# A change to a kernel

A Trainium2 kernel in Tile. Each change is traced through the code before it is run; then its result is given, and at the end why.

## The inputs

From the reference program:

~~~python
D_MODEL = 1024
BATCH = 1
SEQ = 512
DEPTH = 1
HEAD_DIM = 64
ROPE_THETA = 500000.0
ROT_DIM = HEAD_DIM // 4
Q_BLOCK = 128
NEG_INF = -1e30
DIFF_HEADS = 4
DIFF_QK_DIM = HEAD_DIM
DIFF_V_DIM = 2 * HEAD_DIM
MLA_HEADS = 8
MLA_Q_RANK = 384
MLA_KV_RANK = 256
MLA_NOPE_DIM = 64
MLA_ROPE_DIM = 32
MLA_V_DIM = 64
DIL_PATTERNS = ((128, 1), (512, 4), (2048, 16))
DIL_GROUPS = len(DIL_PATTERNS)
DIL_HEADS = 4
DIL_QK_DIM = HEAD_DIM
DIL_V_DIM = 2 * HEAD_DIM
BRANCH_A = DIFF_HEADS * DIFF_V_DIM
BRANCH_B = MLA_HEADS * MLA_V_DIM
BRANCH_C = DIL_HEADS * DIL_V_DIM
N_BRANCHES = 3
IN_SIZES = (DIFF_HEADS * 2 * DIFF_QK_DIM, DIFF_HEADS * 2 * DIFF_QK_DIM, DIFF_HEADS * DIFF_V_DIM,
            MLA_Q_RANK, MLA_KV_RANK, MLA_ROPE_DIM,
            DIL_GROUPS * DIL_HEADS * DIL_QK_DIM, DIL_GROUPS * DIL_HEADS * DIL_QK_DIM,
            DIL_GROUPS * DIL_HEADS * DIL_V_DIM,
            N_BRANCHES * D_MODEL)
IN_WIDTH = int(sum(IN_SIZES))
N_EXPERTS = 16
TOP_K = 2
~~~

The reference program's inputs, by name, type and shape:

~~~text
x: float32 [1, 512, 1024]
positions: int32 [1, 512]
ln_in_g: float32 [1024]
ln_in_b: float32 [1024]
w_in: float32 [1, 1024, 8352]
b_gate: float32 [1, 3072]
lam_q1: float32 [1, 64]
lam_k1: float32 [1, 64]
lam_q2: float32 [1, 64]
lam_k2: float32 [1, 64]
diff_norm_g: float32 [1, 128]
mla_q_norm_g: float32 [1, 384]
mla_kv_norm_g: float32 [1, 256]
w_mla_qb: float32 [1, 384, 768]
w_mla_kvb: float32 [1, 256, 1024]
w_branch_a: float32 [1, 512, 1024]
w_branch_b: float32 [1, 512, 1024]
w_branch_c: float32 [1, 512, 1024]
w_out: float32 [1, 1024, 1024]
ln1_g: float32 [1, 1024]
ln1_b: float32 [1, 1024]
router_w: float32 [1024, 16]
router_bias: float32 [16]
w_exp_gate: float32 [1, 16, 1024, 256]
w_exp_up: float32 [1, 16, 1024, 256]
w_exp_down: float32 [1, 16, 256, 1024]
w_sh_gate: float32 [1, 1024, 256]
w_sh_up: float32 [1, 1024, 256]
w_sh_down: float32 [1, 256, 1024]
ln2_g: float32 [1, 1024]
ln2_b: float32 [1, 1024]
~~~

## The kernel

This version passes the check below. Parts that the changes do not touch are left out, as marked.

~~~python
import math
from contextlib import ExitStack
import concourse.bass as bass
import concourse.tile as tile
from concourse import mybir
from concourse._compat import with_exitstack
import concourse._compat as _compat
def _warn_once_fixed(msg, *args, **kwargs):
    pass
_compat.warn_once_per_call_stack = _warn_once_fixed
_compat.log.warn_once_per_call_stack = _warn_once_fixed
try:
    import concourse.bass as _b
    _b.log.warn_once_per_call_stack = _warn_once_fixed
except Exception:
    pass
F32 = mybir.dt.float32
FR = mybir.dt.float32r
BF = mybir.dt.bfloat16
I32 = mybir.dt.int32
AF = mybir.ActivationFunctionType
OP = mybir.AluOpType
AX = mybir.AxisListType
PSUM = bass.MemoryType.PSUM
DRAM = bass.MemoryType.DRAM
D = 1024
S = 512
NT = 4
KB = 8
NE = 16
NL = 2
CAP = 128
ALPHA = 2.0 ** 0.25
LAM_INIT = 0.8 - 0.6 * math.exp(-0.0)
WCH = 2048
NEG = -1e30
THETA = 500000.0
PLAN = "P0 P1 S0 A0 P2 S2 A1 P3 P4 S3 A2 P5 S5 A3 L0 L1 L2 N T Q0 H0 H1 Q1 H2 H3 Q2 H4 H5 Q3 H6 H7 P6 P7 S6 P8 S7 P9 C0 P10 S9 P11 S10 P12 C1 P13 S12 P14 S13 P15 C2 P16 S15 P17 S16 C3"
ORDER = ("u0 m u1 P20 P21 P30 a0 A0 P22 g0 P31 a1 A1 P23 g1 P32 T0 a2 A2 P33 b g2 a3 T1 A3 R0 M0 g3 R1 c T2 s0 N0 R2 f0 s1 T3 M1 R3 r N1 M2 f1 "
         "h0 N2 k o0 M3 i0 f2 h1 o1 N3 i1 S10 X f3 h2 S11 h3")
AFTER = {0: "o2 i2", 2: "D0", 4: "D1", 6: "D2", 8: "D3"}
class Recorder:
    def __init__(self, engine, ops):
        self.engine, self.ops = engine, ops
    def __getattr__(self, name):
        return lambda *a, **k: self.ops.append(lambda: getattr(self.engine, name)(*a, **k))
class Body:
    def __init__(self, ctx, tc, a, stop=None, dbg=None, cap=CAP):
        self.ctx, self.tc, self.nc, self.a = ctx, tc, tc.nc, a
        self.stop, self.dbg, self.cap = stop, dbg or {}, cap
        self.alt = 0
    def dump(self, name, ap):
        if name in self.dbg:
            self.nc.sync.dma_start(self.dbg[name], ap)
    def recip_sqrt(self, pool, v, eps, n):
        steps = self.recip_sqrt_steps(pool, v, eps, n)
        while True:
            try:
                next(steps)
            except StopIteration as r:
                return r.value
    def recip_sqrt_steps(self, pool, v, eps, n):
        nc = self.nc
        ve = pool.tile([128, n], F32, name="rs_v", bufs=4)
        y = pool.tile([128, n], F32, name="rs_y", bufs=4)
        t = pool.tile([128, n], F32, name="rs_t", bufs=4)
# ... lines 67 to 77 left out
        return y
    def mm3(self, out, lh, ll, rh, rl, start, stop):
        nc = self.nc
        nc.tensor.matmul(out, lh, rh, start=start, stop=False)
        nc.tensor.matmul(out, lh, rl, start=False, stop=False)
        nc.tensor.matmul(out, ll, rh, start=False, stop=stop)
    def slot_tile(self, kind):
        n = self.wn[kind]
        self.wn[kind] = (n + 1) % sum(b[kind] for _, *b in self.wps)
        for pool, *b in self.wps:
            if n < b[kind]:
                return pool.tile([128, self.wlen], FR if kind in (1, 2) else F32, name=f"w{kind}", bufs=b[kind])
            n -= b[kind]
    def wpools(self, wlen, *pools):
        self.wlen, self.wps, self.wn = wlen, list(pools), [0, 0, 0, 0]
    def wstart(self, src, n, kind=0):
        raw = self.slot_tile(kind)
        self.nc.sync.dma_start(raw[:, :n], src)
        return raw
    def wsplit(self, raw, n, steps=1, eng=None):
        hi, lo = self.slot_tile(1), self.slot_tile(2)
        for i in range(0, n, n // steps):
            cs = slice(i, i + n // steps)
            self.split(hi[:, cs], lo[:, cs], raw[:, cs], eng)
        return hi, lo
    def wload(self, src, n):
        return self.wsplit(self.wstart(src, n), n)
    def split(self, hi, lo, src, eng=None):
        nc = self.nc
        nc.scalar.activation(hi, src, AF.Copy)
        (eng or nc.vector).tensor_sub(lo, src, hi.bitcast(F32))
    def evac(self, out, src):
        self.alt ^= 1
        if self.alt:
            self.nc.scalar.activation(out, src, AF.Copy)
        else:
            self.nc.vector.tensor_copy(out, src)
    def mm_bank(self):
        return self.ps.tile([128, 512], F32, name="mm", bufs=2)
    def tr_bank(self):
        return self.ps.tile([128, 512], F32, name="tr", bufs=2)
    def sc_bank(self):
        return self.ps.tile([128, 512], F32, name="sc", bufs=2)
    def pv_bank(self):
        return self.ps.tile([128, 512], F32, name="pv", bufs=1)
    def consts(self):
        nc, tc, ctx = self.nc, self.tc, self.ctx
        cp = self.cp = ctx.enter_context(tc.tile_pool(name="consts", bufs=1))
        self.wctx = ExitStack()
        self.wp = self.wctx.enter_context(tc.tile_pool(name="w", bufs=2))
        self.wpools(1024, (self.wp, 2, 3, 3, 0))
        self.ps = ctx.enter_context(tc.tile_pool(name="psum", bufs=1, space=PSUM))
        self.dp = ctx.enter_context(tc.tile_pool(name="dram", bufs=1, space=DRAM))
        self.pos = cp.tile([128, NT], I32, name="pos")
        nc.gpsimd.dma_start(self.pos, self.a["positions"])
        self.inv = cp.tile([128, 24], F32, name="inv")
        nc.gpsimd.dma_start(self.inv, self.a["inv_freq"].to_broadcast([128, 24]))
        self.jp = cp.tile([128, 128], I32, name="jp")
        nc.gpsimd.iota(self.jp, pattern=[[1, 128]], base=0, channel_multiplier=-1)
        self.idf = cp.tile([128, 128], F32, name="idf")
        nc.vector.tensor_scalar(self.idf, self.jp, 0.0, None, op0=OP.is_equal)
        self.idr = cp.tile([128, 128], FR, name="idr")
        nc.vector.tensor_scalar(self.idr, self.jp, 0.0, None, op0=OP.is_equal)
    def rope_tables(self):
        nc, cp = self.nc, self.cp
        W = 24
        posf = cp.tile([128, NT], F32, name="posf")
# ... lines 145 to 147 left out
        for n in ("ang", "k", "kh", "kl", "t", "u", "cos", "sin"):
            f[n] = (cp if n in ("cos", "sin") else self.t0).tile([128, NT, W], F32, name="rp_" + n)
        v = nc.vector
        sh = [128, NT, W]
        v.tensor_tensor(f["ang"], posf[:, :, None].to_broadcast(sh), inv[:, None, :].to_broadcast(sh), op=OP.mult)
        def rnd(out, src, scale):
            v.tensor_scalar(out, src, scale, None, op0=OP.mult)
            v.tensor_scalar(out, out, 12582912.0, None, op0=OP.add)
            v.tensor_scalar(out, out, -12582912.0, None, op0=OP.add)
# ... lines 157 to 172 left out
        PI = 3.1415925
# ... lines 174 to 180 left out
    def masks(self):
        nc, cp = self.nc, self.cp
        dm = self.jp
        mk = cp.tile([128, 9, 128], BF, name="mk")
        ta = self.t0.tile([128, 128], F32, name="mk_a")
        tb = self.t0.tile([128, 128], F32, name="mk_b")
        def band(out, lo, hi):
            nc.vector.tensor_scalar(ta, dm, float(lo), None, op0=OP.is_lt)
            nc.vector.tensor_scalar(tb, dm, float(hi), None, op0=OP.is_gt)
            nc.vector.tensor_add(ta, ta, tb)
            nc.vector.tensor_scalar(out, ta, NEG, None, op0=OP.mult)
# ... lines 192 to 199 left out
        ki = self.t0.tile([128, 128], I32, name="mk_i")
# ... lines 201 to 203 left out
    def vectors(self):
        nc, cp, a = self.nc, self.cp, self.a
        def cols(name, n):
            t = cp.tile([128, n], F32, name="v_" + name)
            nc.gpsimd.dma_start(t, a[name])
            return t
# ... lines 210 to 215 left out
        lam = self.t0.tile([128, 4, 64], F32, name="lam")
        nc.gpsimd.dma_start(lam, a["lam"].to_broadcast([128, 256]))
        pr = self.t0.tile([128, 2, 64], F32, name="lam_p")
        nc.vector.tensor_mul(pr, lam[:, 0:4:2, :], lam[:, 1:4:2, :])
        sm = cp.tile([128, 2], F32, name="lam_s")
        nc.vector.reduce_sum(sm, pr, axis=AX.X)
        nc.scalar.activation(sm, sm, AF.Exp)
        self.nlam = cp.tile([128, 1], F32, name="nlam")
        nc.vector.tensor_sub(self.nlam, sm[:, 1:2], sm[:, 0:1])
        nc.vector.tensor_scalar(self.nlam, self.nlam, -LAM_INIT, None, op0=OP.add)
        self.ones = cp.tile([128, 128], F32, name="ones")
        nc.vector.memset(self.ones, 1.0 / 128)
        self.eps6 = cp.tile([128, 1], F32, name="eps6")
        nc.vector.memset(self.eps6, 1e-6)
    def ln_norm(self, pool, x, gb):
        nc = self.nc
        st = pool.tile([128, 2, 6], F32, name="ln_st", bufs=2)
        for i in range(2):
            nc.vector.bn_stats(st[:, i, :], x[:, i * 512:(i + 1) * 512])
        mv = pool.tile([128, 2], F32, name="ln_mv", bufs=2)
        nc.vector.bn_aggr(mv, st)
        rs = self.recip_sqrt(pool, mv[:, 1:2], 1e-5, 1)
        nm = pool.tile([128, 1], F32, name="ln_nm", bufs=2)
        nc.vector.scalar_tensor_tensor(nm, mv[:, 0:1], -1.0, rs, op0=OP.mult, op1=OP.mult)
        nc.scalar.activation(x, x, AF.Identity, scale=rs, bias=nm)
        nc.vector.tensor_mul(x, x, gb[:, 0])
        nc.gpsimd.tensor_add(x, x, gb[:, 1])
    def to_T(self, x, c, hi, lo):
        nc = self.nc
        for g in range(2):
            p = self.tr_bank()
            for k in range(4):
                kb = 4 * g + k
                nc.tensor.transpose(p[:, k * 128:(k + 1) * 128], x[:, kb * 128:(kb + 1) * 128], self.idf)
            sl = slice(c * 128, (c + 1) * 128)
            pv = p.rearrange("p (a b) -> p a b", a=4)
            self.split(hi[:, 4 * g:4 * g + 4, sl], lo[:, 4 * g:4 * g + 4, sl], pv)
    def ln_in(self):
        nc, tc, a = self.nc, self.tc, self.a
        self.xctx = ExitStack()
        xp = self.xctx.enter_context(tc.tile_pool(name="xnT", bufs=1, side="right", reuse_waits="tile"))
        self.xh = xp.tile([128, KB, S], FR, name="xh")
        self.xl = xp.tile([128, KB, S], FR, name="xl")
        self.octx = ExitStack()
        self.op = self.octx.enter_context(tc.tile_pool(name="outs", bufs=1, side="right", reuse_waits="tile"))
        self.xn_dram = self.dp.tile([NT, 128, D], F32, name="xn_dram")
        with tc.tile_pool(name="ln0", bufs=1) as lp:
            xs = []
            xin = a["x"].rearrange("(i c) d -> c i d", c=NT)
            for c in range(NT):
                xt = lp.tile([128, D], F32, name="x_in", bufs=NT)
                nc.sync.dma_start(xt, xin[c])
                xs.append(xt)
            gb = lp.tile([128, 2, D], F32, name="gb")
            nc.sync.dma_start(gb, a["ln_in"].to_broadcast([128, 2 * D]))
            for c in range(NT):
                x = xs[c]
# ... lines 273 to 275 left out
    def proj(self, src, ncols, use):
        n = 4 * ncols
        W = [[t[:, :n].rearrange("p (k n) -> p k n", k=4) for t in self.wload(src[:, i * n:(i + 1) * n], n)]
             for i in range(2)]
        for c2 in range(2):
            p = self.mm_bank().rearrange("p (c n) -> p c n", c=2)
            for l in range(2):
                c = 2 * c2 + l
                for kb in range(KB):
                    sl = slice(c * 128, (c + 1) * 128)
                    self.mm3(p[:, l, :ncols], self.xh[:, kb, sl], self.xl[:, kb, sl], W[kb // 4][0][:, kb % 4, :],
                             W[kb // 4][1][:, kb % 4, :], kb == 0, kb == KB - 1)
            use(c2, p[:, :, :ncols])
    def rope(self, q, nh, off, half, coff):
        g = self.nc.gpsimd
        sh = [128, NT, nh, half]
        cs = self.cos[:, :, None, coff:coff + half].to_broadcast(sh)
        sn = self.sin[:, :, None, coff:coff + half].to_broadcast(sh)
        x1 = q[:, :, :, off:off + half]
        x2 = q[:, :, :, off + half:off + 2 * half]
        t = [self.qp.tile([128, 128], F32, name=f"rt{i}", bufs=1)[:, :NT * nh * half]
             .rearrange("p (c h d) -> p c h d", c=NT, h=nh) for i in range(4)]
        g.tensor_tensor(t[0], x1, cs, op=OP.mult)
        g.tensor_tensor(t[1], x2, sn, op=OP.mult)
        g.tensor_tensor(t[2], x2, cs, op=OP.mult)
        g.tensor_tensor(t[3], x1, sn, op=OP.mult)
        g.tensor_tensor(x1, t[0], t[1], op=OP.subtract)
        g.tensor_tensor(x2, t[2], t[3], op=OP.add)
    def qf(self):
        return self.qp.tile([128, NT, 256], F32, name="qf", bufs=3)
    def T(self):
        return self.ap.tile([128, S], FR, name="T", bufs=16)
    def V(self):
        return self.ap.tile([128, 2, NT, 128], FR, name="V", bufs=4)
    def E(self):
        return self.ap.tile([128, 768], F32, name="e", bufs=4)
    def small(self, n, name):
        return self.ap.tile([128, n], F32, name=name, bufs=6)
    def stack_T(self, u, kind):
        nc = self.nc
        hl = self.ap.tile([128, NT, 3, 64], FR, name="hl", bufs=2)
# ... lines 317 to 334 left out
        def use(c2, p):
            if n_u:
                self.evac(qf[:, 2 * c2:2 * c2 + 2, :w], p[:, :, :w])
            for i, V in enumerate(v_tiles):
                sl = slice(w + 128 * i, w + 128 * (i + 1))
                self.split(V[:, 0, 2 * c2:2 * c2 + 2, :], V[:, 1, 2 * c2:2 * c2 + 2, :], p[:, :, sl])
# ... lines 341 to 345 left out
    def stacks(self, qf, kinds):
        return [self.stack_T(qf[:, :, u, :], k) for u, k in enumerate(kinds)]
    def softmax_exp(self, src, out, nmax, scale, rsum):
        nc = self.nc
        sm = self.small(1, "sm")
        nc.scalar.activation(out, src, AF.Exp, bias=nmax, scale=scale, accum_out=sm)
        nc.vector.reciprocal(rsum, sm)
    def pt_tiles(self):
        return (self.ap.tile([128, 1536], FR, name="pth", bufs=2), self.ap.tile([128, 1536], FR, name="ptl", bufs=2))
    def p_T(self, e, l, pth, ptl):
        nc = self.nc
        p = self.tr_bank()
        for kb in range(NT):
            nc.tensor.transpose(p[:, kb * 128:(kb + 1) * 128], e[:, kb * 128:(kb + 1) * 128], self.idf)
        hv = pth[:, :1024].rearrange("p (k n) -> p k n", k=NT)[:, :, l * 128:(l + 1) * 128]
        lv = ptl[:, :1024].rearrange("p (k n) -> p k n", k=NT)[:, :, l * 128:(l + 1) * 128]
        self.split(hv, lv, p.rearrange("p (k n) -> p k n", k=NT))
# ... lines 363 to 389 left out
    def kinds(self, n):
        return ("qqqk", "kk", "")[n % 3] if n >= 6 else "" if n % 3 == 1 else "qqkk"
# ... lines 392 to 394 left out
        for half in range(2):
# ... lines 396 to 428 left out
        nc.scalar.activation(sq, ms, AF.Ln, bias=self.eps6)
        nc.scalar.activation(sq, sq, AF.Exp, scale=-0.5)
        nc.vector.scalar_tensor_tensor(o, o, self.dng, sq, op0=OP.mult, op1=OP.mult)
        nc.gpsimd.dma_start(self.out_dram[h], o)
    def latent_proj(self, i):
        if i == 0:
            t = self.cq = self.qf()
        elif i == 1:
            t = self.cq2 = self.qf()[:, :, :128]
            self.kr = self.ap.tile([128, NT, 32], F32, name="kr", bufs=1)
        else:
            t = self.ckv = self.qf()
        def use(c2, p):
            cs = slice(2 * c2, 2 * c2 + 2)
            self.evac(t[:, cs], p[:, :, :t.shape[2]])
            if i == 1:
                self.evac(self.kr[:, cs], p[:, :, 128:160])
# ... lines 446 to 448 left out
    def latent_norm(self):
        nc = self.nc
        ss = self.ap.tile([128, 3, NT], F32, name="b_ss", bufs=1)
# ... lines 452 to 457 left out
        rs = self.recip_sqrt(self.ap, ss[:, 0:2].rearrange("p a b -> p (a b)"), 1e-6, 2 * NT)
# ... lines 459 to 474 left out
    def b_proj(self, pr):
# ... lines 476 to 482 left out
        V = self.V()
# ... lines 484 to 503 left out
        scale = 96 ** -0.5
# ... lines 505 to 514 left out
        for half in range(2):
# ... lines 516 to 540 left out
    def attn_c(self, h, q, k, Vs):
        nc = self.nc
        pv = self.pv_bank()
        for half in range(2):
# ... lines 545 to 587 left out
        if h == 3:
            t = self.ap.tile([128, 1536], FR, name="pth", bufs=2)
# ... lines 590 to 595 left out
    def attention(self):
        tc = self.tc
        self.out_dram = self.dp.tile([12, 128, S], F32, name="out_dram")
        self.g_dram = self.dp.tile([3, 8, 2, 128, S], F32, name="g_dram")
        with tc.tile_pool(name="attn", bufs=1, reuse_waits="tile") as self.ap, \
                tc.tile_pool(name="qf", bufs=1, reuse_waits="tile") as self.qp:
# ... lines 602 to 610 left out
    def side_weights(self, src):
        raw = self.wp.tile([128, 1024], F32, name="graw", bufs=1)
        self.nc.sync.dma_start(raw, src)
        hi, lo = [self.wp.tile([128, 1024], FR, name=n, bufs=1) for n in ("ghi", "glo")]
        self.split(hi, lo, raw)
        return hi, lo
    def gm_bank(self):
        return self.ps.tile([128, 512], F32, name="gm", bufs=1)
    def gate(self, e, j):
        nc = self.nc
        n = 8 * e + j
        hi, lo = [t.rearrange("p (k n) -> p k n", k=KB) for t in self.side_weights(self.a["w_gate"][n])]
        p = self.gm_bank()
        for kb in range(KB):
            self.mm3(p, hi[:, kb], lo[:, kb], self.xh[:, kb], self.xl[:, kb], kb == 0, kb == KB - 1)
        t = self.ap.tile([128, S], F32, name="gt", bufs=2)
        nc.scalar.activation(t, p, AF.Tanh, scale=0.5, bias=self.hbg[:, n:n + 1])
        return t
    def store_gates(self, e):
        for j in range(8):
            self.nc.gpsimd.dma_start(self.g_dram[e, j, 0], self.gate(e, j))
    def branch_out(self, e, k):
        raw = self.ap.tile([128, S], F32, name="gt", bufs=2)
        self.nc.sync.dma_start(raw, self.out_dram[4 * e + k])
        hi, lo = [self.op.tile([128, S], FR, name=n, bufs=4) for n in ("och", "ocl")]
        self.split(hi, lo, raw)
        return hi, lo
    def branch_mm(self, p, j, w, outs, ks):
        cs = slice(j % 2 * 128, (j % 2 + 1) * 128)
        w = [t[:, :1024].rearrange("p (k n) -> p k n", k=4) for t in w]
        for k in ks:
            self.mm3(p, w[0][:, k, cs], w[1][:, k, cs], *outs[k], k == 0, k == 3)
    def gated(self, p, t, u=None):
        self.nc.vector.scalar_tensor_tensor(t, t, 1.0, p, op0=OP.add, op1=OP.mult)
        if u is not None:
            self.nc.gpsimd.tensor_add(t, t, u)
    def store_branch(self, e):
        nc = self.nc
        outs = [self.branch_out(e, k) for k in range(4)]
        for j in range(8):
            if j % 2 == 0:
                w = self.side_weights(self.a["w_br"][e, j // 2])
            t = self.ap.tile([128, S], F32, name="gt", bufs=2)
            nc.sync.dma_start(t, self.g_dram[e, j, 0])
            u = None
            if e:
                u = self.ap.tile([128, S], F32, name="gt", bufs=2)
# ... lines 658 to 662 left out
    def last_branch(self):
# ... lines 664 to 668 left out
        def begin(j):
# ... lines 670 to 675 left out
            else:
                g[j] = [self.ap.tile([128, S], F32, name="gt", bufs=2) for _ in range(2)]
# ... lines 678 to 693 left out
    def mix(self):
        nc, tc, a = self.nc, self.tc, self.a
        def pool(name, ctx=self.ctx, **kw):
            return ctx.enter_context(tc.tile_pool(name=name, bufs=1, reuse_waits="tile", **kw))
        self.lnp = pool("ln")
        self.xp = pool("xT")
        xp = pool("x1")
        self.x1 = [xp.tile([128, D], F32, name=f"x1{c}") for c in range(NT)]
        self.wp = pool("w2")
        self.wpools(WCH, (self.wp, 3, 4, 4, 1))
        self.yp = pool("ys")
# ... lines 705 to 707 left out
        self.gb1 = pool("gb1", gctx).tile([128, 2, D], F32, name="gb1")
# ... lines 709 to 714 left out
        W = {}
        self.st = [self.lnp.tile([128, 4, 6], F32, name=f"st{c}") for c in range(NT)]
        def wout(q):
            W[q] = [t.rearrange("p (k n) -> p k n", k=KB) for t in self.wsplit(raw[q], WCH, 1 if q else 4)]
        def part(q, c):
            p = self.mm_bank()
            sl = slice(c * 128, (c + 1) * 128)
            for kb in range(KB):
                self.mm3(p[:, :256], self.xh[:, kb, sl], self.xl[:, kb, sl], W[q][0][:, kb], W[q][1][:, kb], kb == 0,
                         kb == KB - 1)
            xs = self.x1[c][:, q * 256:(q + 1) * 256]
            nc.vector.scalar_tensor_tensor(xs, xs, ALPHA, p[:, :256], op0=OP.mult, op1=OP.add)
            nc.vector.bn_stats(self.st[c][:, q], xs)
# ... lines 728 to 736 left out
        self.rest = lambda: self.region(part, gctx, pool)
    def region(self, part, gctx, pool):
        nc, a = self.nc, self.a
        shw, xT, ps, hs, hT, oh, ix = [], {}, {}, {}, {}, {}, {}
# ... lines 741 to 744 left out
        def token(t, n):
# ... lines 746 to 788 left out
                def use(half, y):
                    xs = x[:, half * 512:(half + 1) * 512]
                    nc.vector.scalar_tensor_tensor(xs, xs, ALPHA, y, op0=OP.mult, op1=OP.add)
# ... lines 792 to 806 left out
            elif t == "X":
                self.exT = {0: self.x_T(self.xg.pop(0))}
            elif t == "S":
                self.esplit(n // 10, n % 10)
# ... lines 811 to 814 left out
    def run(self, order):
        for s in order.split():
            self.token(s[0], int(s[1:] or 0))
    def token(self, t, n):
        self.region_step(t, n)
    def estart(self, e, ks):
        self.eraw.setdefault(e, {}).update({k: self.wstart(self.a["w_exp"][e, k], WCH, k // 2 * 3) for k in ks})
    def esplit(self, e, k, eng=None):
        self.eW.setdefault(e, {})[k] = self.wsplit(self.eraw[e][k], WCH, eng=eng)
    def moe_loads(self):
        nc, a, rp = self.nc, self.a, self.lnp
        self.rw = rp.tile([128, KB, 16], F32, name="rw")
        nc.gpsimd.dma_start(self.rw, a["router_w"])
        self.rb = rp.tile([128, NE], F32, name="rb")
        nc.gpsimd.dma_start(self.rb, a["router_bias"].to_broadcast([128, NE]))
    def moe_consts(self):
        nc, rw, rp = self.nc, self.rw, self.lnp
        self.rhl = rp.tile([128, KB, 32], FR, name="rhl")
        nc.vector.tensor_copy(self.rhl[:, :, 0:16], rw)
        nc.vector.tensor_sub(self.rhl[:, :, 16:32], rw, self.rhl[:, :, 0:16].bitcast(F32))
        self.lg = rp.tile([128, NT, NE], F32, name="lg")
        it = self.xp.tile([128, 256], F32, name="h", bufs=2)[:, :128].bitcast(I32)
        nc.gpsimd.iota(it, pattern=[[1, 128]], base=1, channel_multiplier=0)
        self.itf = rp.tile([128, 128], F32, name="itf")
        nc.gpsimd.tensor_copy(self.itf, it)
        self.Lm = rp.tile([128, 128], BF, name="Lm")
        nc.vector.tensor_scalar(self.Lm, self.jp, 0.0, None, op0=OP.is_gt)
        self.on = rp.tile([128, 128], BF, name="on")
        nc.vector.memset(self.on, 1.0)
        self.pw = rp.tile([128, NE], F32, name="pw")
        nc.vector.tensor_scalar(self.pw, self.itf[:, :NE], -1.0, NE + 1.0, op0=OP.mult, op1=OP.add)
        self.eb = rp.tile([128, NE], F32, name="eb")
        nc.vector.tensor_scalar(self.eb, self.itf[:, :NE], float(CAP), -float(CAP), op0=OP.mult, op1=OP.add)
        self.tk = rp.tile([128, NT, 2], BF, name="tk")
        pi = rp.tile([128, 1], I32, name="pi")
# ... lines 850 to 853 left out
        self.x1_dram = self.dp.tile([S, D], F32, name="x1_dram")
        self.ys_dram = self.dp.tile([(NE - NL) * CAP, D], F32, name="ys_dram")
    def ln1_norm(self, c):
        nc, x = self.nc, self.x1[c]
        mv = self.lnp.tile([128, 2], F32, name="ln_mv", bufs=2)
        nc.vector.bn_aggr(mv, self.st[c])
        rs = self.recip_sqrt(self.lnp, mv[:, 1:2], 1e-5, 1)
        nm = self.lnp.tile([128, 1], F32, name="ln_nm", bufs=2)
        nc.vector.scalar_tensor_tensor(nm, mv[:, 0:1], -1.0, rs, op0=OP.mult, op1=OP.mult)
        self.rs1[c] = rs, nm
    def ln1_apply(self, c):
        nc, x = self.nc, self.x1[c]
        rs, nm = self.rs1[c]
        for i in range(2):
            cs = slice(i * 512, (i + 1) * 512)
            nc.scalar.activation(x[:, cs], x[:, cs], AF.Identity, scale=rs, bias=nm)
    def ln1_scale(self, c):
        nc, x, gb = self.nc, self.x1[c], self.gb1
        for i in range(2):
            cs = slice(i * 512, (i + 1) * 512)
            nc.vector.tensor_mul(x[:, cs], x[:, cs], gb[:, 0, cs])
            (nc.vector if c == NT - 1 else nc.gpsimd).tensor_add(x[:, cs], x[:, cs], gb[:, 1, cs])
    def ln1_logits(self, c, xh, xl):
        nc = self.nc
        p = self.pv_bank()
        for kb in range(KB):
            nc.tensor.matmul(p[:, :32], xh[:, kb], self.rhl[:, kb], start=(kb == 0), stop=False)
            nc.tensor.matmul(p[:, :16], xl[:, kb], self.rhl[:, kb, 0:16], start=False, stop=(kb == KB - 1))
        t = self.lnp.tile([128, NE], F32, name="lgt", bufs=2)
        nc.vector.tensor_copy(t, p[:, 16:32])
        nc.vector.tensor_add(self.lg[:, c], p[:, 0:16], t)
    def route(self, tiles):
        nc, v = self.nc, self.nc.vector
        n = len(tiles)
        ts = slice(tiles[0], tiles[0] + n)
        new = self.lnp.tile
        def R(*sh):
            self.cnt = getattr(self, "cnt", 0) + 1
            return new([128, *sh], F32, name=f"r{self.cnt}")
        if tiles[0] == 0:
            for k in ("rs", "o1", "o2", "sel"):
                setattr(self, k, new([128, NT, NE], BF if k == "sel" else F32, name="r_" + k))
        s, o1, o2 = [t[:, ts] for t in (self.rs, self.o1, self.o2)]
        b = R(n, NE)
        nc.scalar.activation(s, self.lg[:, ts], AF.Exp, scale=-1.0)
        v.tensor_scalar(s, s, 1.0, None, op0=OP.add)
        v.reciprocal(s, s)
        v.tensor_add(b, s, self.rb[:, None, :].to_broadcast([128, n, NE]))
        g = b.rearrange("p c (g k) -> p (c g) k", k=4)
        P = R(4 * n, 6)
# ... lines 904 to 907 left out
        v.reduce_max(gs.rearrange("p c g -> p (c g)"), P, axis=AX.X)
        def first_max(o, src, m, op=OP.is_equal, scale=None):
            sh = list(src.shape)
            w = self.pw[:, None, :sh[2]].to_broadcast(sh)
            mx = R(n)
            if n == 1:
                v.reduce_max(mx, src, axis=AX.X)
                v.scalar_tensor_tensor(o[:, 0], src[:, 0], mx, self.pw[:, :sh[2]], op0=OP.is_equal, op1=OP.mult)
                v.reduce_max(mx, o, axis=AX.X)
                v.tensor_scalar(o[:, 0], o[:, 0], mx, scale, op0=op, op1=OP.mult if scale else OP.bypass)
                return
            v.reduce_max(mx, src, axis=AX.X)
            v.tensor_tensor(o, src, mx[:, :, None].to_broadcast(sh), op=OP.is_equal)
            v.tensor_tensor(o, o, w, op=OP.mult)
            v.reduce_max(mx, o, axis=AX.X)
            v.tensor_tensor(o, o, mx[:, :, None].to_broadcast(sh), op=op)
            if scale:
                v.tensor_scalar(o, o, scale, None, op0=OP.mult)
        first_max(pen, gs, None, OP.not_equal, -1e30)
        v.tensor_tensor(g, g, pen.rearrange("p c g -> p (c g)")[:, :, None].to_broadcast([128, 4 * n, 4]), op=OP.add)
        first_max(o1, b, None)
        v.scalar_tensor_tensor(b, o1, -3e30, b, op0=OP.mult, op1=OP.add)
        first_max(o2, b, None)
        v.tensor_add(self.sel[:, ts], o1, o2)
    def route_ranks(self):
        nc, v, sel = self.nc, self.nc.vector, self.sel
        p = self.pv_bank()
        for c in range(NT):
            o = p[:, c * NE:(c + 1) * NE]
            for k in range(c):
                nc.tensor.matmul(o, self.on, sel[:, k], start=(k == 0), stop=False)
            nc.tensor.matmul(o, self.Lm, sel[:, c], start=(c == 0), stop=True)
        for k in range(NT):
            nc.tensor.matmul(p[:, 64:64 + NE], self.on, sel[:, k], start=(k == 0), stop=(k == NT - 1))
        self.rkm = self.lnp.tile([128, NT, NE], F32, name="r_rkm")
        v.scalar_tensor_tensor(self.rkm.rearrange("p a b -> p (a b)"), p[:, :64], 1.0,
                               sel.rearrange("p a b -> p (a b)"), op0=OP.add, op1=OP.mult)
        self.rk = self.lnp.tile([128, 5, NE], F32, name="r_rk")
        nc.scalar.activation(self.rk.rearrange("p a b -> p (a b)"), p[:, :80], AF.Copy)
    def route_late(self):
        self.late = []
        v, g = [Recorder(e, self.late) for e in (self.nc.vector, self.nc.gpsimd)]
        rk, s, o1, o2 = self.rk[:, :NT], self.rs, self.o1, self.o2
        def R(*sh, dt=F32):
            self.cnt += 1
            return self.lnp.tile([128, *sh], dt, name=f"r{self.cnt}")
# ... lines 954 to 956 left out
        v.tensor_copy(far, ok)
        v.memset(far[:, :, NE - NL:], 0.0)
        v.tensor_add(se, rk, self.eb[:, None, :].to_broadcast([128, NT, NE]))
        v.tensor_mul(se, se, far)
        w = [R(NT), R(NT)]
        self.slot = []
# ... lines 963 to 973 left out
        self.w = []
        self.wlast = R(NL, NT)
        for k, o in enumerate((o1, o2)):
            v.tensor_mul(w[k], w[k], tot)
            l = self.wlast if k == 0 else R(NL, NT)
            lt = l.rearrange("p e c -> p c e")
            v.tensor_mul(lt, o[:, :, NE - NL:], ok[:, :, NE - NL:])
            v.tensor_tensor(lt, lt, w[k][:, :, None].to_broadcast([128, NT, NL]), op=OP.mult)
            if k:
                v.tensor_add(self.wlast, self.wlast, l)
            v.tensor_mul(u, o, far)
            f = R(NT)
# ... lines 986 to 991 left out
        for k, o in enumerate((o1, o2)):
            v.tensor_mul(u, o, ok)
            v.tensor_tensor(u, u, w[k][:, :, None].to_broadcast([128, NT, NE]), op=OP.mult)
            if k == 0:
                v.tensor_copy(ov, u)
            else:
                v.tensor_add(ov, ov, u)
        self.over_dram = self.dp.tile([NE, 128, NT], F32, name="over_dram")
# ... lines 1000 to 1003 left out
    def tick(self, n=1):
        for op in self.late[:n]:
            op()
        self.late = self.late[n:]
    def gather_oh(self, e):
        oh = self.ep.tile([128, NT, 128], BF, name="ohx", bufs=2)
        self.nc.vector.tensor_tensor(oh, self.itf[:, None, :].to_broadcast([128, NT, 128]),
                                     self.rkm[:, :, e, None].to_broadcast([128, NT, 128]), op=OP.is_equal)
        return oh
    def gather_ix(self, oh):
        p = self.pv_bank()
        for c in range(NT):
            self.nc.tensor.matmul(p[:, :2], oh[:, c], self.tk[:, c], start=(c == 0), stop=(c == NT - 1))
        return p
    def gather_rows(self, p):
        nc = self.nc
        f = self.ep.tile([128, 1], F32, name="ixf", bufs=3)
        nc.vector.reduce_sum(f, p[:, :2], axis=AX.X)
        ix = self.ep.tile([128, 1], I32, name="ix", bufs=3)
        nc.vector.tensor_copy(ix, f)
        xg = self.ep.tile([128, D], F32, name="xg", bufs=3)
        nc.gpsimd.indirect_dma_start(out=xg, out_offset=None, in_=self.x1_dram,
                                     in_offset=bass.IndirectOffsetOnAxis(ap=ix[:, :1], axis=0))
        return xg
    def x_T(self, x, pool=None):
        xh, xl = [(pool or self.xp).tile([128, KB, 128], FR, name=n, bufs=1 if pool else 2) for n in ("xgh", "xgl")]
        self.to_T(x, 0, xh, xl)
        return xh, xl
    def ffn_in(self, xh, xl, W, p=None, kbs=range(KB)):
        p = self.mm_bank() if p is None else p
        for kb in kbs:
            w = [t.rearrange("p (k n) -> p k n", k=4) for t in W[kb // 4]]
            self.mm3(p, xh[:, kb], xl[:, kb], w[0][:, kb % 4], w[1][:, kb % 4], kb == 0, kb == KB - 1)
        return p
    def ffn_act(self, p):
        nc = self.nc
        h = self.xp.tile([128, 256], F32, name="h", bufs=2)
        nc.scalar.activation(h, p[:, :256], AF.Silu)
        nc.vector.tensor_mul(h, h, p[:, 256:])
        return h
    def ffn_hT(self, h):
        nc = self.nc
        t = self.tr_bank()
        for k in range(2):
            nc.tensor.transpose(t[:, k * 128:(k + 1) * 128], h[:, k * 128:(k + 1) * 128], self.idf)
        hT = self.xp.tile([128, 2, 128], F32, name="hT", bufs=6)
        nc.scalar.activation(hT, t[:, :256].rearrange("p (a b) -> p a b", a=2), AF.Copy)
        return hT
    def ffn_out(self, hT, w, use):
        w = w.rearrange("p (k n) -> p k n", k=2)
        for half in range(2):
            y = self.sc_bank()
            cs = slice(half * 512, (half + 1) * 512)
            for k in range(2):
                self.nc.tensor.matmul(y, hT[:, k], w[:, k, cs], start=k == 0, stop=k == 1)
            use(half, y)
    def ffn(self, xh, xl, W, use):
        self.ffn_out(self.ffn_hT(self.ffn_act(self.ffn_in(xh, xl, W))), W[2], use)
    def ffn_weights(self, src):
        return [self.wload(src[i], WCH) for i in range(2)] + [self.wstart(src[2], WCH, 3)]
    def overflow(self):
        nc, a = self.nc, self.a
        with self.tc.For_i(0, NE, 1) as e:
            g = self.ep.tile([128, NT], F32, name="over_g", bufs=1)
            nc.sync.dma_start(g, self.over_dram[bass.ds(e, 1)].rearrange("e p c -> p (e c)"))
            W = self.ffn_weights([a["w_exp"][bass.ds(e, 1), i].rearrange("e p n -> p (e n)") for i in range(3)])
            for c in range(NT):
                x = self.ep.tile([128, D], F32, name="xg", bufs=3)
                nc.sync.dma_start(x, self.x1_dram[c * 128:(c + 1) * 128])
                xh, xl = self.x_T(x)
                def use(half, y):
                    xs = self.x1[c][:, half * 512:(half + 1) * 512]
                    nc.vector.scalar_tensor_tensor(xs, y, g[:, c:c + 1], xs, op0=OP.mult, op1=OP.add)
                self.ffn(xh, xl, W, use)
    def experts(self):
        nc = self.nc
        xg, W, split = self.xg, self.eW, self.esplit
        xT, hT = self.exT, {}
        self.yl, self.ohT = {}, {}
        def out(e):
            if e >= NE - NL:
                t = self.slot_tile(2)
                self.yl[e] = (t[:, :D], t[:, D:])
                def use(half, y):
                    cs = slice(half * 512, (half + 1) * 512)
                    self.split(self.yl[e][0][:, cs], self.yl[e][1][:, cs], y)
            else:
                ys = self.yp.tile([128, D], F32, name="ys", bufs=2)
                def use(half, y):
                    nc.scalar.activation(ys[:, half * 512:(half + 1) * 512], y, AF.Copy)
            self.ffn_out(hT.pop(e), self.eraw[e][2], use)
            if e < NE - NL:
                nc.gpsimd.dma_start(self.ys_dram[e * CAP:(e + 1) * CAP], ys)
        self.route_late()
        for e in range(NE):
            nxt = e + 1 if e + 1 < NE else None
            oh = None
            if e + 3 < NE:
                self.estart(e + 3, range(3))
            p = self.ffn_in(*xT.pop(e), W[e])
            if nxt and e:
                for k in range(2):
                    split(nxt, k)
                    self.tick()
            if e + 3 < NE:
                oh = self.gather_oh(e + 3)
                self.tick()
            self.run(AFTER.get(e, ""))
            late = e + 3 - NL if NE <= e + 3 < NE + NL else None
            if late is not None:
                oh = self.last_oh(late)
            h = self.ffn_act(p)
            self.tick()
            if nxt:
                xT[nxt] = self.x_T(xg.pop(nxt))
            if e:
                out(e - 1)
            if nxt is None:
                rows = self.back()
            hT[e] = self.ffn_hT(h)
            self.tick()
            if late is not None:
                self.last_T(late, oh)
            elif oh is not None:
                oh = self.gather_ix(oh)
            if oh is not None and late is None:
                xg[e + 3] = self.gather_rows(oh)
            if e == 10:
                self.tick(99)
        self.combine(rows, range(2))
        out(NE - 1)
        self.combine(rows, range(2, NT))
        self.yt = {(0, half): self.to_tokens(0, half) for half in range(2)}
    def back(self):
        rows = []
        for c in range(NT):
            ys = self.slot_tile(0 if c < 3 else 1).bitcast(F32).rearrange("p (k n) -> p k n", k=2)
            for k in range(2):
                self.nc.gpsimd.indirect_dma_start(
                    out=ys[:, k], out_offset=None, in_=self.ys_dram,
                    in_offset=bass.IndirectOffsetOnAxis(ap=self.slot[k][:, c:c + 1], axis=0))
            rows.append(ys)
        return rows
    def combine(self, rows, tiles):
        nc = self.nc
        for c in tiles:
            x = self.x1[c]
            for k in range(2):
                y, w = rows[c][:, k], self.w[k][:, c:c + 1]
                if c == NT - 1:
                    nc.scalar.activation(y, y, AF.Copy, scale=w)
                    nc.gpsimd.tensor_add(x, x, y)
                else:
                    nc.vector.scalar_tensor_tensor(x, y, w, x, op0=OP.mult, op1=OP.add)
    def last_oh(self, e):
        nc = self.nc
        w = self.yp.tile([128, NT, 128], F32, name="ohw", bufs=1)
        for c in range(NT):
            nc.vector.tensor_scalar(w[:, c], self.itf, self.rkm[:, c, e, None], self.wlast[:, e - NE + NL, c, None],
                                    op0=OP.is_equal, op1=OP.mult)
        return w
    def last_T(self, e, w):
        p = self.pv_bank()
        for c in range(NT):
            self.nc.tensor.transpose(p[:, c * 128:(c + 1) * 128], w[:, c], self.idf)
        if not self.ohT:
            self.ohs = self.slot_tile(0).bitcast(FR).rearrange("p (e k n) -> p e k n", e=NL, k=2)
        self.ohT[e] = [self.ohs[:, e - NE + NL, k] for k in range(2)]
        self.split(*self.ohT[e], p)
    def to_tokens(self, c, half):
        y = (self.mm_bank() if half else self.sc_bank()) if c else self.pv_bank() if half else self.gm_bank()
        ts, cs = slice(c * 128, (c + 1) * 128), slice(half * 512, (half + 1) * 512)
        for e in range(NE - NL, NE):
            oh, ys = self.ohT[e], self.yl[e]
            self.mm3(y, oh[0][:, ts], oh[1][:, ts], ys[0][:, cs], ys[1][:, cs], e == NE - NL, e == NE - 1)
        return y
    def ln2(self, gb):
        nc = self.nc
        out = self.a["out"].rearrange("(i c) d -> c i d", c=NT)
        chain, scale = {}, {}
        for c in range(NT + 1):
            small, big = chain.get(c - 1, iter(())), scale.get(c - 2, iter(()))
            if c < NT:
                st = self.lnp.tile([128, 2, 6], F32, name="ln_st", bufs=2)
                x = self.x1[c]
                chain[c] = self.ln_chain(x, st)
                scale[c] = self.ln_scale(x, gb, out[c], c == NT - 1)
            for half in range(2):
                if c < NT:
                    cs = slice(half * 512, (half + 1) * 512)
                    y = self.yt.pop((c, half), None)
                    nc.vector.tensor_add(x[:, cs], x[:, cs], self.to_tokens(c, half) if y is None else y)
                    self.step(small, 2)
                    nc.vector.bn_stats(st[:, half, :], x[:, cs])
                    self.step(big, 1)
                    self.step(small, 2)
                else:
                    self.step(small, 2)
                    self.step(big, 1)
            self.step(small, 99)
            self.step(big, 99)
        self.step(scale[NT - 1], 99)
    def step(self, ops, n):
        for _ in range(n):
            next(ops, None)
    def ln_chain(self, x, st):
        nc = self.nc
        mv = self.lnp.tile([128, 2], F32, name="ln_mv", bufs=2)
        nc.vector.bn_aggr(mv, st)
        yield
        rs = yield from self.recip_sqrt_steps(self.lnp, mv[:, 1:2], 1e-5, 1)
        nm = self.lnp.tile([128, 1], F32, name="ln_nm", bufs=2)
        nc.vector.scalar_tensor_tensor(nm, mv[:, 0:1], -1.0, rs, op0=OP.mult, op1=OP.mult)
        for i in range(2):
            cs = slice(i * 512, (i + 1) * 512)
            nc.scalar.activation(x[:, cs], x[:, cs], AF.Identity, scale=rs, bias=nm)
    def ln_scale(self, x, gb, out, last):
        nc = self.nc
        for i in range(2):
            cs = slice(i * 512, (i + 1) * 512)
            nc.vector.tensor_mul(x[:, cs], x[:, cs], gb[:, 0, cs])
            (nc.vector if last else nc.gpsimd).tensor_add(x[:, cs], x[:, cs], gb[:, 1, cs])
            if last:
                nc.sync.dma_start(out[:, cs], x[:, cs])
            if i == 0:
                yield
        if not last:
            nc.sync.dma_start(out, x)
    def moe(self):
        nc, tc, a = self.nc, self.tc, self.a
        with tc.manual_schedule():
            self.rest()
            self.experts()
        gb2 = self.slot_tile(1).bitcast(F32).rearrange("p (k n) -> p k n", k=2)
        nc.sync.dma_start(gb2, a["ln2"].to_broadcast([128, 2 * D]))
        most = nc.values_load(self.most[0:1, 0:1], min_val=0, max_val=S,
                              skip_runtime_bounds_check_because="a count of tokens")
# ... lines 1241 to 1245 left out
def hybrid_encoder_kernel(ctx: ExitStack, tc: tile.TileContext, a, stop=None, dbg=None, cap=CAP):
    b = Body(ctx, tc, a, stop, dbg, cap)
    b.consts()
    with tc.tile_pool(name="t0", bufs=1) as b.t0:
        b.ln_in()
        b.vectors()
        b.rope_tables()
        b.masks()
    b.attention()
    b.mix()
    b.moe()
# ... lines 1257 to 1266 left out
    def blk(*parts):
        b = np.concatenate([w[:, :, o:o + n] for o, n in parts], axis=2)
        return b.transpose(1, 0, 2).reshape(128, -1)
# ... lines 1270 to 1300 left out
    def gated(g, u, d):
        n = g.shape[0]
        gu = np.concatenate([g, u], axis=2).reshape(n, 2, 4, 128, 512).transpose(0, 1, 3, 2, 4).reshape(n, 2, 128, WCH)
        d = d.reshape(n, 1, 2, 128, D).transpose(0, 1, 3, 2, 4).reshape(n, 1, 128, WCH)
        return np.concatenate([gu, d], axis=1)
# ... lines 1306 to 1308 left out
def kernel(**inputs):
    import numpy as np
    import concourse.bacc as bacc
    from concourse.bass_utils import run_bass_kernel_spmd
    nc = bacc.Bacc("TRN2", target_bir_lowering=False, num_devices=1)
    arrays, aps = {}, {}
    for name, v in layout(inputs).items():
        arrays[f"in_{name}"] = v
        aps[name] = nc.dram_tensor(f"in_{name}", v.shape, mybir.dt.from_np(v.dtype), kind="ExternalInput").ap()
    aps["out"] = nc.dram_tensor("out_0", (S, D), F32, kind="ExternalOutput").ap()
    with tile.TileContext(nc, schedule_with_timeline_sim=True) as tc:
        hybrid_encoder_kernel(tc, aps)
    r = run_bass_kernel_spmd(nc, [arrays], core_ids=[0])
    return np.asarray(r.results[0]["out_0"]).reshape(1, S, D)
~~~

## The check

Each version is built for the chip and then run in the instruction-level simulator with its race detector on. The run must end, and the outputs must be finite and agree with the reference within bounds. A version can fail by a data race, a semaphore race, a deadlock, NaN or inf, wrong values, a read of memory that it has not written, or a refusal by the build. The simulator fills memory that was never written with NaN and refuses most reads of bytes that still belong to an earlier tile. Tile gives a tile its slot at its first write; tiles of one tag take their slots in the order in which the code first writes them, while other ready work may be reordered; a deadlock over slots is found when the kernel is built. The race detector takes semaphore waits and drains, with what follows from them, as order. Queue order serves between TensorE's matmuls and transposes, except in the row-tile case below; on another engine it does not order a compute instruction's write after an earlier compute instruction's read, whatever the distance. It also counts as data races, when nothing orders them, two engines on one PSUM bank and 32-partition quadrant, reads included; two matmuls from different row tiles of one tiling mode into one bank and quadrant; and two Pool instructions in which different Q7 cores both read or both write the same 16 partitions, the cores being counted from each operand's start partition. A wait on an engine's compute instruction covers its earlier compute instructions. Most reads of SBUF or PSUM bytes last written under another tensor's name are refused, padding included.

## Change 1, to the kernel above

~~~diff
--- before.py
+++ after.py
@@ -28,7 +28,7 @@
 NT = 4
 KB = 8
 NE = 16
-NL = 2
+NL = 3
 CAP = 128
 ALPHA = 2.0 ** 0.25
 LAM_INIT = 0.8 - 0.6 * math.exp(-0.0)
@@ -1079,14 +1079,17 @@
         nc = self.nc
         xg, W, split = self.xg, self.eW, self.esplit
         xT, hT = self.exT, {}
-        self.yl, self.ohT = {}, {}
+        self.yl, self.ohT, self.wsl, self.yt = {}, {}, {}, {}
         def out(e):
             if e >= NE - NL:
-                t = self.slot_tile(2)
-                self.yl[e] = (t[:, :D], t[:, D:])
+                t = self.slot_tile(1 if e == NE - 1 else 2)
+                hi, lo = self.yl[e] = (t[:, :D], t[:, D:])
+                w = self.wsl[e]
                 def use(half, y):
                     cs = slice(half * 512, (half + 1) * 512)
-                    self.split(self.yl[e][0][:, cs], self.yl[e][1][:, cs], y)
+                    nc.scalar.activation(hi[:, cs], y, AF.Copy, scale=w)
+                    nc.vector.scalar_tensor_tensor(lo[:, cs], y, w, hi[:, cs].bitcast(F32), op0=OP.mult,
+                                                   op1=OP.subtract)
             else:
                 ys = self.yp.tile([128, D], F32, name="ys", bufs=2)
                 def use(half, y):
@@ -1100,6 +1103,8 @@
             oh = None
             if e + 3 < NE:
                 self.estart(e + 3, range(3))
+            if e == NE - 2:
+                rows = self.back()
             p = self.ffn_in(*xT.pop(e), W[e])
             if nxt and e:
                 for k in range(2):
@@ -1112,14 +1117,16 @@
             late = e + 3 - NL if NE <= e + 3 < NE + NL else None
             if late is not None:
                 oh = self.last_oh(late)
+            if nxt is None:
+                self.combine(rows, range(2))
             h = self.ffn_act(p)
             self.tick()
+            if nxt is None:
+                self.combine(rows, range(2, 3))
             if nxt:
                 xT[nxt] = self.x_T(xg.pop(nxt))
             if e:
                 out(e - 1)
-            if nxt is None:
-                rows = self.back()
             hT[e] = self.ffn_hT(h)
             self.tick()
             if late is not None:
@@ -1130,14 +1137,18 @@
                 xg[e + 3] = self.gather_rows(oh)
             if e == 10:
                 self.tick(99)
-        self.combine(rows, range(2))
+        for half in range(2):
+            self.to_tokens(0, half, range(NE - NL, NE - 1))
         out(NE - 1)
-        self.combine(rows, range(2, NT))
-        self.yt = {(0, half): self.to_tokens(0, half) for half in range(2)}
+        self.combine(rows, range(3, NT))
+        self.to_tokens(1, 0, range(NE - NL, NE - 1))
+        for half in range(2):
+            self.to_tokens(0, half, range(NE - 1, NE))
+        self.to_tokens(1, 0, range(NE - 1, NE))
     def back(self):
         rows = []
         for c in range(NT):
-            ys = self.slot_tile(0 if c < 3 else 1).bitcast(F32).rearrange("p (k n) -> p k n", k=2)
+            ys = self.slot_tile(3 if c == 1 else 0).rearrange("p (k n) -> p k n", k=2)
             for k in range(2):
                 self.nc.gpsimd.indirect_dma_start(
                     out=ys[:, k], out_offset=None, in_=self.ys_dram,
@@ -1156,26 +1167,34 @@
                 else:
                     nc.vector.scalar_tensor_tensor(x, y, w, x, op0=OP.mult, op1=OP.add)
     def last_oh(self, e):
-        nc = self.nc
-        w = self.yp.tile([128, NT, 128], F32, name="ohw", bufs=1)
+        oh = self.yp.tile([128, NT, 128], F32, name="ohw", bufs=1)
+        self.nc.vector.tensor_tensor(oh, self.itf[:, None, :].to_broadcast([128, NT, 128]),
+                                     self.rkm[:, :, e, None].to_broadcast([128, NT, 128]), op=OP.is_equal)
+        return oh
+    def last_T(self, e, oh):
+        nc = self.nc
+        p, q = self.pv_bank(), self.gm_bank()
         for c in range(NT):
-            nc.vector.tensor_scalar(w[:, c], self.itf, self.rkm[:, c, e, None], self.wlast[:, e - NE + NL, c, None],
-                                    op0=OP.is_equal, op1=OP.mult)
-        return w
-    def last_T(self, e, w):
-        p = self.pv_bank()
+            nc.tensor.transpose(p[:, c * 128:(c + 1) * 128], oh[:, c], self.idf)
         for c in range(NT):
-            self.nc.tensor.transpose(p[:, c * 128:(c + 1) * 128], w[:, c], self.idf)
+            nc.tensor.matmul(q[:, :1], oh[:, c], self.wlast[:, e - NE + NL, c, None], start=c == 0, stop=c == NT - 1)
         if not self.ohT:
-            self.ohs = self.slot_tile(0).bitcast(FR).rearrange("p (e k n) -> p e k n", e=NL, k=2)
-        self.ohT[e] = [self.ohs[:, e - NE + NL, k] for k in range(2)]
-        self.split(*self.ohT[e], p)
-    def to_tokens(self, c, half):
-        y = (self.mm_bank() if half else self.sc_bank()) if c else self.pv_bank() if half else self.gm_bank()
+            self.ohs = self.slot_tile(0).bitcast(FR).rearrange("p (e n) -> p e n", e=4)
+        self.ohT[e] = self.ohs[:, e - NE + NL]
+        nc.scalar.activation(self.ohT[e], p, AF.Copy)
+        self.wsl[e] = self.lnp.tile([128, 1], F32, name="wsl", bufs=NL)
+        nc.vector.tensor_copy(self.wsl[e], q[:, :1])
+    def to_tokens(self, c, half, experts):
+        y = self.yt.get((c, half))
+        if y is None:
+            bank = (self.gm_bank, self.pv_bank, self.mm_bank, self.mm_bank, self.sc_bank, self.sc_bank, self.tr_bank,
+                    self.tr_bank)[2 * c + half]
+            y = self.yt[c, half] = bank()
         ts, cs = slice(c * 128, (c + 1) * 128), slice(half * 512, (half + 1) * 512)
-        for e in range(NE - NL, NE):
-            oh, ys = self.ohT[e], self.yl[e]
-            self.mm3(y, oh[0][:, ts], oh[1][:, ts], ys[0][:, cs], ys[1][:, cs], e == NE - NL, e == NE - 1)
+        for e in experts:
+            for part in self.yl[e]:
+                self.nc.tensor.matmul(y, self.ohT[e][:, ts], part[:, cs], start=e == NE - NL and part is self.yl[e][0],
+                                      stop=False)
         return y
     def ln2(self, gb):
         nc = self.nc
@@ -1186,15 +1205,17 @@
             if c < NT:
                 st = self.lnp.tile([128, 2, 6], F32, name="ln_st", bufs=2)
                 x = self.x1[c]
-                chain[c] = self.ln_chain(x, st)
+                chain[c] = self.ln_chain(c, st)
                 scale[c] = self.ln_scale(x, gb, out[c], c == NT - 1)
             for half in range(2):
                 if c < NT:
                     cs = slice(half * 512, (half + 1) * 512)
-                    y = self.yt.pop((c, half), None)
-                    nc.vector.tensor_add(x[:, cs], x[:, cs], self.to_tokens(c, half) if y is None else y)
+                    y = self.yt.get((c, half))
+                    if y is None:
+                        y = self.to_tokens(c, half, range(NE - NL, NE))
+                    nc.tensor.matmul(y, self.idf, x[:, cs], start=False, stop=True)
                     self.step(small, 2)
-                    nc.vector.bn_stats(st[:, half, :], x[:, cs])
+                    nc.vector.bn_stats(st[:, half, :], y)
                     self.step(big, 1)
                     self.step(small, 2)
                 else:
@@ -1206,8 +1227,8 @@
     def step(self, ops, n):
         for _ in range(n):
             next(ops, None)
-    def ln_chain(self, x, st):
-        nc = self.nc
+    def ln_chain(self, c, st):
+        nc, x = self.nc, self.x1[c]
         mv = self.lnp.tile([128, 2], F32, name="ln_mv", bufs=2)
         nc.vector.bn_aggr(mv, st)
         yield
@@ -1216,7 +1237,7 @@
         nc.vector.scalar_tensor_tensor(nm, mv[:, 0:1], -1.0, rs, op0=OP.mult, op1=OP.mult)
         for i in range(2):
             cs = slice(i * 512, (i + 1) * 512)
-            nc.scalar.activation(x[:, cs], x[:, cs], AF.Identity, scale=rs, bias=nm)
+            nc.scalar.activation(x[:, cs], self.yt[c, i], AF.Identity, scale=rs, bias=nm)
     def ln_scale(self, x, gb, out, last):
         nc = self.nc
         for i in range(2):
~~~

### Trace

1. The hunks in order.
- `NL = 3`: experts 13, 14, 15 return through one-hot matmuls; `ys_dram` has 13·128 rows; `wlast` is [128, 3, 4].
- `out(e)`: `yl[15]` from tag w1, `yl[13]`, `yl[14]` from w2; the hi/lo split is scaled by `wsl[e]`.
- `rows = self.back()` moves to the top of trip e = 14.
- `combine` of tiles 0, 1, 2 moves into trip 15.
- Tail: `to_tokens` groups opened early on gm, pv, mm; `combine` of tile 3.
- `back`: tiles 0, 2, 3 from w0, tile 1 from w3.
- `last_oh`: unweighted one-hot in `ohw`. `last_T`: pv and gm banks, an N=1 fp32 matmul into `q[:, :1]`, `ohs` as [128, 4, 512], new tag `wsl` with 3 slots.
- `to_tokens`: one bank per (c, half), two matmuls per expert, never `stop`.
- `ln2`, `ln_chain`: an identity matmul adds `x` in PSUM; `bn_stats` and the normalising activation read the bank.

2. Are the `ys_dram` rows written before `back()` reads them? `out(e - 1)` runs in trip e, and the store is under `if e < NE - NL`, so rows of experts 0..12 are stored by trip 13. `back()` runs at the top of trip 14, after `out(12)`. The slot indices come from `route_late`, flushed by `self.tick(99)` at e == 10. The index arithmetic uses `far`, zeroed by `v.memset(far[:, :, NE - NL:], 0.0)`, which follows `NL`. Part of it is left out. The order holds.

3. When does `late` fire? `late = e + 3 - NL if NE <= e + 3 < NE + NL`: with NL = 3, e + 3 in 16..18 gives e = 13, 14, 15 and late = e. `last_T(13)` in trip 13 writes `wsl[13]`; `out(13)` reads it in trip 14. `wsl[14]` is written in trip 14 and read in trip 15; `wsl[15]` in trip 15 and read by the tail `out(15)`. Three tiles, three slots. `wlast` is complete after trip 10. Every read follows its write.

4. Tag w0, 3 slots by `self.wpools(WCH, (self.wp, 3, 4, 4, 1))`. Whether left-out lines of `region` call `wpools` again with more slots cannot be seen. `estart` puts k = 0, 1 in kind 0 (`k // 2 * 3` = 0) and k = 2 in kind 3.
A count disagrees here: `estart(e + 3, range(3))` loads the down weights three experts ahead into kind 3, while `eraw[e][2]` is read only by `out(e)` in trip e + 1. At the top of trip e the tiles of e - 1, e, e + 1, e + 2 are unread and e + 3 is requested. One slot cannot carry that in the passing code, so the printed counts are not the ones in force during `experts`; the form `(pool, *b)` with several pools points to a later change of the counts in left-out lines. The true counts are unknown.

5. Live tiles by kind, new against old, without the totals.
- Kind 0, old: `ohs` (trip 14) plus 3 rows of `back` in trip 15: four long-lived tiles, at a time when only raw tiles already split were retired (raw 15 is split in trip 14).
- Kind 0, new: the last `estart` is at e = 12 (expert 15). `ohs` is first written in trip 13, when raw 15 (two tiles) is still unsplit and raw 14 has been split earlier in trip 13. At the top of trip 14, `back` takes three more kind-0 tiles while raw 15 awaits `split(15, k)` later in the same trip.
Does a gather wait for a slot freed only by work behind it? The gathers sit on the GpSimd queue. The slots of raw 15 are freed by ScalarE and VectorE splits, which need w1/w2 slots freed by `ffn_in` matmuls. None of these needs GpSimd in trip 14: `gather_rows` last ran at e = 12, and the last `ys` store is in trip 13. The gathers can stall without a cycle. Long-lived total stays four: `ohs` and three rows, as before.
A remaining risk is rotation: `slot_tile` steps through pools by counter, so a row could land on the slot that `ohs` holds to the end. Order of allocation: raw15 k0, raw15 k1, `ohs`, row 0, row 2, row 3. Four consecutive allocations from `ohs` on, the same run of four as in the old code (`ohs`, then rows 0, 1, 2), so if at least four slots rotate, no row meets `ohs`.
- Kind 3: row 1 is requested at the top of trip 14, when down weights 13, 14, 15 are unread; the steady state needed more than that.
- Kinds 1, 2: `yl[13]` (trip 14) and `yl[14]` (trip 15) in w2, `yl[15]` in w1 in place of the old row 3, then `gb2` in w1. In w2 the order is lo15 k0, lo15 k1, `yl[13]`, `yl[14]`; with four slots these take the slots of lo14, free after `ffn_in(14)`. No cycle shows.

6. PSUM banks. Tags: mm 2, tr 2, sc 2, pv 1, gm 1, eight in all. Tail: gm for (0,0), pv for (0,1), both free after `last_T(15)` evacuates. `out(15)` uses sc. (1,0) takes an mm slot; the other is taken by (1,1) in `ln2`; (2,·) take sc, (3,·) take tr. Each group owns a bank, so one `start` clears no other group's bits; the Trainium skill, page "PSUM — Partial Sum Buffer", states that the clear covers only the bank of the output. `start` is true once, at expert 13 hi.
In `last_T`, `q[:, :1]` starts at c = 0, on a bank apart from `p`.

7. The overflow path. Between `experts()` and `ln2` the left-out lines of `moe` call `overflow` under a condition. It needs `mm_bank`, `tr_bank`, `sc_bank`. Open across it: gm, pv and one mm slot. `ffn_in` there needs one mm tile at a time, read by `ffn_act` before the next, so one free slot suffices. The old code held only gm and pv. Whether Tile allots the free mm slot inside the loop depends on the builder; a third early group on mm is the new exposure. It also needs w1/w2 slots while `yl[13]`, `yl[14]`, `yl[15]`, `gb2` stay live: two held in each tag, and `ffn_weights` needs two hi and two lo at once, which four slots just give.

8. Operands and values. `matmul(y, self.idf, x[:, cs])` has both operands F32; the others in the group are both FR. `oh[:, c]` and `wlast[..., None]` are F32, giving per-slot weight q[j] = Σ oh[t, j]·w[t]. `ohT` holds exact 0/1, so no lo part is needed. In `use`, `hi` is written by ScalarE and read by VectorE along with `y` (one PSUM input), ordered by Tile. Empty slots get weight 0 on finite rows. `x` is read by the identity matmul after `combine`, then overwritten by the activation from `self.yt[c, i]`; all readers of a bank are serialised. `ys[:, k]` in kinds 0 and 3 is F32, so dropping the bitcast is right.

9. Weighing. No printed line gives a certain fault. The riskiest new access is the early `back()` in trip 14, closed for data by `out(12)` in trip 13 and for slots by the absence of GpSimd work in the splits that free raw 15. The possible faults, in order: a slot deadlock at build from the held mm bank or the w1/w2 tiles across `overflow`, then a refusal of the N=1 fp32 matmul. The forecast is a pass.

Verdict before the run: it passes the check (chance of passing: 62 in 100).

### Result

The version deadlocked.

~~~text
DeadlockException: Deadlock detected!
Tile mm_10479 (needed by I-10432, BassTileConditionalBlock from kernel.py::1262) is waiting for a slot of tag 'mm' (without tag= or offset=, a tile's tag is its name) of pool 'psum' (bufs=2); only 1 of that tag's slots is held (by mm_10411), but this control-flow block can't start until as many are free as its body uses.
If the tiles on a line above must be live at the same time, raise bufs= for their tag or give some of them another tag.
  line 1340, in kernel: with tile.TileContext(nc, schedule_with_timeline_sim=True) as tc:
~~~

## Trying a fix

The message says that the conditional block I-10432 cannot start: its body uses both slots of tag 'mm' (bufs=2), and mm_10411 holds one. The block is likely the guarded call of `overflow`, whose four `ffn_in` calls take mm tiles. The holder is the bank of `self.to_tokens(1, 0, ...)`, opened in the tail of `experts` and last read by `ln_chain` in `ln2`, behind the block. Step 7 counted one free slot as enough, but the block needs both at entry. With the block's body and the bank counts as they are, a repair has to keep mm empty across the block. `overflow` also uses both tr and both sc banks, and gm and pv hold tile 0, so no other bank can carry (1, 0). The patch takes out both early calls; `ln2` already opens a missing group over all three experts.

~~~diff
--- before.py
+++ after.py
@@ -1142,8 +1142,6 @@
         out(NE - 1)
         self.combine(rows, range(3, NT))
-        self.to_tokens(1, 0, range(NE - NL, NE - 1))
         for half in range(2):
             self.to_tokens(0, half, range(NE - 1, NE))
-        self.to_tokens(1, 0, range(NE - 1, NE))
     def back(self):
         rows = []
~~~

Only gm and pv stay held across the block, as in the passing kernel, and `ln2` gives (1, 0) its start and all six expert matmuls. The first fault may have hidden a wait in w1, where `yl[15]` and `gb2` stay live beside two hi tiles of `overflow`. Those are four consecutive tiles, which four slots carry. The fp32 matmuls have not yet been run. A pass is likely. Chance of passing: 80 in 100.

The patched version passed the check.

The run confirms that both `mm` slots are free at the block once the two `to_tokens(1, 0, ...)` calls go; the patched version was not run on a chip. The patch cures the fault for the check and gives up only the early opening of group (1, 0). The forecast's "which four slots carry" rests on counts that left-out lines may change. The pass shows that the slots suffice, not how many there are.

## Why change 1 failed

The deciding rule is the message's: a control-flow block starts only when as many slots of a tag are free as its body newly takes (at most `bufs`), however briefly the body holds each. The block waits for the release, and the release waits for `ln2` behind the block. In the passing kernel `self.yt` held only (0,0) and (0,1), on gm and pv, which `overflow` does not use. The lines of `moe` that open the block and call `overflow` and `ln2` are left out, so that the block holds the call of `overflow` and that `ln2` stands behind it is inferred; the tag, the held slot and the rule are the message's own.

On a chip. The build stops while the instructions are being ordered, so no program exists and nothing reaches a chip.

The trace in hindsight. Step 7 reached the place and closed it wrongly: "`ffn_in` there needs one mm tile at a time, read by `ffn_act` before the next, so one free slot suffices." It assumed that a block takes slots one by one from whatever is free, admitted that this "depends on the builder", and step 9 still forecast a pass. The printed code showed the exposure: `mm` has `bufs=2`, `overflow` rotates four tiles through it, and the old code held only gm and pv, tags the body does not touch.

Step 7's count of two held in each tag is right: `yl[13]`, `yl[14]` in w2 and `yl[15]`, `gb2` in w1. Step 4 had called the slot counts unknown, so "four slots just give" had no firm basis. Those tiles and the N=1 fp32 matmul stand in the patched version, which passes, so neither was a fault.

Step 5 placed the old `ohs` in trip 14. With `NL = 2` the `late` line gives expert 14 at e = 13, so `last_T` took that tile in trip 13. This does not change the outcome.

To carry over. When a change keeps a tile live across a conditional or loop block, check whether the block's body allocates the same tag; the build requires as many free slots at entry as the body newly takes (at most `bufs`), not one at a time.
